# A change to a kernel

A Trainium2 kernel in raw Bass. Each change is traced through the code before it is run; then its result is given, and at the end why.

## The inputs

From the reference program:

~~~python
D_MODEL = 1024
BATCH = 1
SEQ = 512
DEPTH = 1
GRID_W = 64
CTX_LEN = 256
N_HEADS = 8
N_KV_HEADS = 2
HEAD_DIM = 64
GQA_GROUP = N_HEADS // N_KV_HEADS
ATT_WIDTH = N_HEADS * HEAD_DIM
KV_WIDTH = N_KV_HEADS * HEAD_DIM
CONV_WIDTH = D_MODEL - ATT_WIDTH
CONV_GROUPS = 8
CONV_K = 3
WINDOW = 128
BLOCK = 128
ROPE_THETA = 10000.0
N_EXPERTS = 16
EC_CAPACITY_FACTOR = 2
D_EXPERT = 1024
EPS = 1e-6
IN_WIDTH = ATT_WIDTH + 2 * KV_WIDTH + 3 * CONV_WIDTH
SPLIT_POINTS = [ATT_WIDTH, ATT_WIDTH + KV_WIDTH, ATT_WIDTH + 2 * KV_WIDTH,
                ATT_WIDTH + 2 * KV_WIDTH + CONV_WIDTH, ATT_WIDTH + 2 * KV_WIDTH + 2 * CONV_WIDTH]
DEPTH_2 = 2
N_MIXERS = 2
N_POOL_LAYERS = (DEPTH_2 + 1) // 2
N_MLA_LAYERS = DEPTH_2 // 2
POOL_WINDOWS = (2, 4, 8, 16)
N_POOL_GROUPS = len(POOL_WINDOWS)
POOL_GROUP = D_MODEL // N_POOL_GROUPS
N_HEADS_2 = D_MODEL // 128
QK_NOPE = 128
QK_ROPE = 64
QK_HEAD = QK_NOPE + QK_ROPE
V_HEAD = 128
Q_LORA = 3 * D_MODEL // 4
Q_BLOCK = 128
def setup_inputs(seed=0):
    out = dict(first_inputs(seed))
    for name, value in second_inputs(seed + 1).items():
        if name != "x":
            out[name + "_2"] = value
    return out
def setup_inputs(seed=0):
    import zlib
    import numpy as np
    out = dict(_drawn_inputs(seed))
    spreads = {}
    factors = {'ctx': 3.254,
     'b_ada': 4.1,
     'sink': 8.0,
     'g_ffn': 2.806,
     'mla_q_norm_2': 8.0,
     'mla_kv_norm_2': 7.184,
     'mla_q_head_norm_2': 8.0,
     'mla_k_head_norm_2': 8.0}
    for name, (base, spread) in spreads.items():
        noise = np.random.default_rng([zlib.crc32(name.encode()), seed]).standard_normal(out[name].shape)
        drawn = base * np.exp(spread * noise) if base else spread * noise
        out[name] = __import__('jax').numpy.asarray(drawn.astype(out[name].dtype))
    for name, factor in factors.items():
        out[name] = (out[name] * factor).astype(out[name].dtype)
    return out
~~~

## The kernel

This version passes the check below. Parts that the changes do not touch are left out, as marked.

~~~python
from contextlib import ExitStack
import numpy as np
import concourse.bass as bass
from concourse import mybir
F32 = mybir.dt.float32
F32R = mybir.dt.float32r
I32 = mybir.dt.int32
ALU = mybir.AluOpType
ACT = mybir.ActivationFunctionType
AX_X = mybir.AxisListType.X
P = 128
T = 512
C = 256
D = 1024
KD = D // P
H, HD = 8, 64
NB = T // P
# ... lines 18 to 22 left out
MH, NOPE, ROPE = 8, 128, 64
# ... lines 24 to 27 left out
WIDE = HALF_KF * P
# ... lines 29 to 33 left out
COL, NCOLS = {}, 0
for _n, _k in _names:
    COL[_n] = (NCOLS, _k)
    NCOLS += _k
_tables = [("ident", P), ("turn", P), ("lower", H), ("one_row", 15), ("two_rows", 14), ("slot", SLOTS), ("inv_freq", 1), ("rcount", 15)]
TAB, NTAB = {}, 0
# ... lines 40 to 48 left out
    first, rest, before, low = [], [], [], []
# ... lines 50 to 59 left out
def shape_tables():
# ... lines 61 to 85 left out
    window = np.concatenate([zero, zero, ahead, zero, behind, zero, zero, zero, behind], 1).astype(np.float32)
# ... lines 87 to 90 left out
    rope = np.concatenate([np.tile(np.cos(ang).T, (4, 1)), np.tile(np.sin(ang).T, (4, 1))], 1).astype(np.float32)
# ... lines 92 to 96 left out
def build(nc, A, out):
    st = ExitStack()
    with st:
        def sem(name):
            return st.enter_context(nc.semaphore(name))
        base = 16512
        def place(name, shape, dt, at):
            return nc.alloc_sbuf_tensor_at(name, shape, dt, offset=base + at)
        def up(n):
            return (n + 31) // 32 * 32
        KB = 1024
        TILE = T * 4
        X0, HH, HL, G = 0, 16 * KB, 32 * KB, 48 * KB
        ST = G + KF * 2 * TILE
        WH = ST + STAGE * WIDE * 4
        WL = WH + 2 * WIDE * 4
        TM = WL + 2 * WIDE * 4
        CO = TM + 11 * TILE
        x = place("x", [P, KD, T], F32, X0)
        hH = place("hH", [P, KD, T], F32R, HH)
        hL = place("hL", [P, KD, T], F32R, HL)
# ... lines 118 to 121 left out
        rstd = place("rstd", [P, T], F32, TM + TILE)
        ssq = place("ssq", [P, T], F32, TM + 2 * TILE)
        sq = place("sq", [P, 2, T], F32, TM + 3 * TILE)
        hraw = place("hraw", [P, 2, T], F32, TM + 5 * TILE)
        sg = place("sg", [P, 2, T], F32, TM + 7 * TILE)
        gf = place("gf", [P, 2, T], F32, TM + 9 * TILE)
        cols = place("cols", [P, NCOLS], F32, CO)
        tabs = place("tabs", [P, NTAB], F32, CO + up(NCOLS * 4))
        c2 = CO + up(NCOLS * 4) + up(NTAB * 4)
        ones = place("ones", [P, P], F32, c2)
        eps = place("eps", [P, 1], F32, c2 + 512)
        mod = place("mod", [P, 64], F32, c2 + 544)
        gain1 = place("gain1", [P, 3 * KD], F32, c2 + 544 + 256)
        stat = place("stat", [P, 64], F32, c2 + 544 + 256 + 96)
        qstat = place("qstat", [P, 64], F32, c2 + 1152)
        assert base + c2 + 1152 + 256 <= 229368, base + c2 + 1408
        ctx = place("ctx", [P, KD, C], F32, G)
        cH = place("cH", [P, KD, C], F32R, G + 8 * KB)
        cL = place("cL", [P, KD, C], F32R, G + 16 * KB)
        PT = place("PT", [P, 2, 5, T], F32, G)
        adaw = place("adaw", [P, 4, 1024], F32, G + 24 * KB)
# ... lines 143 to 148 stand in the diff
        window_first = place("window_first", [P, C + 2 * P], F32, G + 54 * KB)
        vT = place("vT", [P, T + C], F32, G + 67 * KB)
        V = place("V", [P, 6, P], F32, G + 70 * KB)
        conv = place("conv", [P, 4, T], F32, G + 73 * KB)
        rope = place("rope", [P, 2, T], F32, G + 81 * KB)
        window = place("window", [P, C + 3 * P], F32, G + 85 * KB)
        catH, catL = hH, hL
        ring = place("ring", [P, 2 * RING, 1024], F32, G + 24 * KB)
        xt = place("xt", [P, NB, D], F32, G)
# ... lines 158 to 160 left out
        xs = place("xs", [P, D], F32, G + 16 * KB)
# ... lines 162 to 203 left out
        V2 = place("V2", [P, NB, D], F32, HL)
        prob2 = place("prob2", [P, 4, T], F32, TM + 7 * TILE)
        cmask = place("cmask", [P, T], F32, TM + 6 * TILE)
# ... lines 207 to 211 left out
        pb = [pair[i // 2][:, 512 * (i % 2):512 * (i % 2) + 512] for i in range(8)]
        def col(name, k=0):
            return cols[:, COL[name][0] + k:COL[name][0] + k + 1]
        def tab(name, n=None):
# ... lines 216 to 226 stand in the diff
        out_taken = sem("out_taken")
        sq_done, ssq_done, norm_summed = sem("sq_done"), sem("ssq_done"), sem("norm_summed")
        std_done, rstd_done = sem("std_done"), sem("rstd_done")
        x_normed, rstd_both = sem("x_normed"), sem("rstd_both")
        h_raw, h_hi, h_lo = sem("h_raw"), sem("h_hi"), sem("h_lo")
# ... lines 232 to 238 left out
        p_turned, pt_act, pt_fifth, pv_done = sem("p_turned"), sem("pt_act"), sem("pt_fifth"), sem("pv_done")
        kz_cleared, kz_ready, window_loaded = sem("kz_cleared"), sem("kz_ready"), sem("window_loaded")
        att_hi, att_lo = sem("att_hi"), sem("att_lo")
        logits_summed, wr_scaled, shift_summed, shift_copied = sem("logits_summed"), sem("wr_scaled"), sem("shift_summed"), sem("shift_copied")
# ... lines 243 to 261 left out
        W_IN, W_OUT, FFN1A = 0, 18, 26
# ... lines 263 to 283 left out
        T_MQ = T_MIN + 9
        T_MOUT = T_MQ + 12
        T_FFN2B = T_MOUT + KD
        NX, NCTX, NH2, NFIN, N1A, NMA, N2A, N1B, NMB, NKL, NQL, N2B = range(12)
        KT = [KD] * 9 + [KKV, KQ, KD]
        WID = [T, C] + [T] * 10
# ... lines 290 to 292 left out
        IS_SPLIT = [q not in (NH2, N1A) for q in range(12)]
        FOLDED = [q in (NH2, NFIN, N1A, NMA, N2A, N1B, NMB, NQL, N2B) for q in range(12)]
        RAW0 = [sum(k for r, k in enumerate(KT[:q]) if not FOLDED[r]) for q in range(12)]
        HI0 = [sum(k for r, k in enumerate(KT[:q]) if r not in (NH2, N1A)) for q in range(12)]
        LO0 = [sum(k for r, k in enumerate(KT[:q]) if IS_SPLIT[r]) for q in range(12)]
# ... lines 298 to 304 left out
        def bank(tile):
            return 2 * (tile % 2)
# ... lines 307 to 324 left out
        def shifted(n, it, by=4):
            return n if it is None else it * by + n
        S2 = (6, 7, 0, 1)
# ... lines 328 to 334 stand in the diff
        rstd_of[NCTX] = sg[:, 0, :]
        rstd_of[NKL] = rstd_q[:, :]
        rstd_of[NQL] = rstd_q[:, :]
        both_gains, final_squared = stat[:, 56:64], stat[:, 48:56]
        LAST = (PAIRS - 1) * 24
        kv_tiles = {n: [4, 5] + list(range(keys(n)[0] // P, keys(n)[1] // P)) for n in range(NB)}
# ... lines 341 to 343 left out
        def _(sp):
            sp.dma_start(cols[:, :], A["cols"]).then_inc(cols_loaded, 16)
            def ada(a):
                if 4 <= a < 20:
# ... lines 348 to 354 stand in the diff
                if n >= STAGE:
                    sp.wait_ge(strip_lo, shifted(n - STAGE + 1, it))
                sp.dma_start(stage[:, n % STAGE, 0:width[n]], src).then_inc(strip_landed[n % STAGE], 16)
            def ffn_tiles(n0, f, it):
                for j in range(2):
                    g = j if it is None else it * 2 + j
                    strip(n0 + 2 * j, A["gate"][f][g], it)
                    strip(n0 + 2 * j + 1, A["up"][f][g], it)
            def ffn(n0, f, start=0):
                down = A["down"][f]
                with sp.Fori(start, KF // 2) as i:
                    ffn_tiles(n0, f, i)
                d0 = n0 + 2 * KF
                with sp.Fori(0, KD // 2) as i:
# ... lines 369 to 405 stand in the diff
            for d in range(8, RING):
                experts(d, 0)
            with sp.Fori(0, PAIRS - 1) as i:
                for d in range(24):
                    sp.wait_ge(exp_used, i * 24 + (d + 1))
                    experts((d + RING) % 24, i + (d + RING) // 24)
            for d in range(8):
                sp.wait_ge(exp_used, LAST + d + 1)
                experts(d + RING, PAIRS - 1)
            for d in range(4):
                sp.wait_ge(exp_used, LAST + RING + d + 1)
                sp.dma_start(ring[:, 2 * d:2 * d + 2, :], A["experts"][PAIRS - 1, 20 + d].rearrange("p (e f) -> p e f", e=2)).then_inc(exp_landed[d], 16)
# ... lines 418 to 459 left out
        def _(act):
            def hi(n, it=None):
                if n >= N_STRIPS:
                    return
                landed = 16 * (n // STAGE + 1)
                act.wait_ge(strip_landed[n % STAGE], shifted(landed, it, 16))
                if FFN1A <= n < FFN1A + 2:
                    act.wait_ge(exp_used, LAST + 18)
                elif FFN1A + 2 <= n < FFN1A + 4 and it is None:
                    act.wait_ge(strip_used, FFN1A)
                elif n >= 2:
                    act.wait_ge(strip_used, shifted(n - 1, it))
                act.activation(halves(n)[0], stage[:, n % STAGE, 0:width[n]], ACT.Copy).then_inc(strip_hi, 1)
# ... lines 473 to 476 left out
            def root(q, features, at=6):
                act.wait_ge(norm_summed, q + 1)
                act.wait_ge(ones_set, 2)
                if q:
                    act.wait_ge(rstd_done, q)
                act.activation(std[:, 0:WID[q]], pb[at][:, 0:WID[q]], ACT.Sqrt, bias=eps[:, 0:1], scale=1.0 / features)\
                   .then_inc(std_done, 1)
            def norm_hi(q, dst, shift=None):
                for k in range(KT[q]):
                    act.wait_ge(h_raw, RAW0[q] + k + 1)
                    src = hraw[:, (RAW0[q] + k) % 2, 0:WID[q]]
                    if shift is None:
                        ins = act.activation(dst[:, k, :], src, ACT.Copy)
                    else:
                        ins = act.activation(dst[:, k, :], src, ACT.Identity, bias=mod[:, shift + k:shift + k + 1])
                    ins.then_inc(h_hi, 1)
            def prepare(q, k, src, gain, it=None):
# ... lines 494 to 497 left out
                scale = cols[:, a + k:a + k + 1] if it is None else cols[:, bass.ds(it * 2 + (a + k), 1)]
                dst = (nH if q == NQL else hH)[:, g, :]
                act.activation(dst, src[:, g, :], ACT.Copy, scale=scale).then_inc(h_hi, 1)
            def ffn(n0, t0, f, q):
                def inner(tile, it):
# ... lines 503 to 505 left out
                    dst = gH[:, tile, :] if it is None else gH[:, it * 2 + tile, :]
# ... lines 507 to 526 left out
                def added(m, it):
# ... lines 528 to 530 left out
                    else:
                        act.wait_ge(ssq_done, shifted(SS0[q1] + m, it, 2) if m or it is not None else SS0[q1])
                        src = x[:, m, :] if it is None else x[:, it * 2 + m, :]
                        act.activation(sq[:, (SQ0[q1] + m) % 2, :], src, ACT.Square).then_inc(sq_done, 1)
                def down(e, it):
                    hi(d0 + e + 2, it)
                    hi(d0 + e + 3, it)
                    if q1 < 12:
                        added(e // 2, it)
                    hi(d0 + e + 4, it)
                    hi(d0 + e + 5, it)
                    if q1 < 12:
                        added(e // 2 + 1, it)
                with act.Fori(0, KD // 2 - 1) as i:
                    down(0, i)
# ... lines 546 to 570 stand in the diff
                act.activation(catH[:, 4 + k, :], conv[:, k, :], ACT.Copy).then_inc(cat_hi, 1)
            def att_exp(u):
                lo_, hi_ = keys(UNITS[u][0])
                act.wait_ge(bias_ready, u + 1)
                p = prob[:, u % 4, 0:C + hi_ - lo_ + 1]
                act.activation(p, p, ACT.Exp, bias=stat[:, 16 + u % 4:17 + u % 4], scale=SCALE1,
                               accum_out=stat[:, 20 + u % 4:21 + u % 4]).then_inc(exp_done, 1)
            def att_turned(u):
                n, a, j = UNITS[u]
                act.wait_ge(p_turned, u + 1)
                if n and a == j == 0:
                    act.wait_ge(pv_done, n)
                if len(kv_tiles[n]) == 5:
                    act.activation(PT[:, j, 4, a * P:(a + 1) * P], pb[5][:, 0:P], ACT.Copy).then_inc(pt_fifth, 1)
                act.activation(PT[:, j, 0:4, a * P:(a + 1) * P],
                               pb[4 + 2 * (u % 2)][:, :].rearrange("p (k q) -> p k q", k=4), ACT.Copy).then_inc(pt_act, 1)
# ... lines 587 to 800 left out
        def _(pe):
            def three(ps, lhs, rhs, first, last):
                (lh, ll), (rh, rl) = lhs, rhs
                pe.matmul(ps, lh, rh, start=first, stop=False)
                pe.matmul(ps, lh, rl, start=False, stop=False)
                return pe.matmul(ps, ll, rh, start=False, stop=last)
            def weights(n, c, w=P):
                high, low = halves(n)
                return high[:, c:c + w], low[:, c:c + w]
            def norm_sum(q, at=6):
                pe.wait_ge(ssq_done, SS0[q] + KT[q] + 1)
                if q:
                    pe.wait_ge(std_done, q)
                else:
                    pe.wait_ge(ones_set, 2)
                pe.matmul(pb[at][:, 0:WID[q]], ones[:, :], ssq[:, 0:WID[q]], start=True, stop=True).then_inc(norm_summed, 1)
            def whole(n, tile, kt, high, low, lows_of=None, heads_of=None):
                pe.wait_ge(strip_lo, n + 1)
                pe.wait_ge(out_taken, tile - 1)
                for k in range(kt):
                    if lows_of is not None:
                        pe.wait_ge(h_lo, lows_of + k + 1)
                    if heads_of is not None:
                        pe.wait_ge(att_lo, heads_of + k + 1)
                    mm = three(pb[bank(tile)][:, :], weights(n, k * P), (high[:, k, :], low[:, k, :]), k == 0, k == kt - 1)
                mm.then_inc(strip_used, 1)
            def mod_sum(b):
                pe.wait_ge(ada_added, 8 * (b - 1))
                pe.wait_ge(mod_ready, b)
                for m in range(KD):
                    mm = pe.matmul(pb[7][:, 8 * b + m:8 * b + m + 1], acc[:, b % 2, m * P:(m + 1) * P], ones[:, 0:1], start=True, stop=True)
# ... lines 832 to 874 stand in the diff
                        mm = pe.transpose(pb[4 + i // 4][:, (i % 4) * P:(i % 4 + 1) * P], vT[:, i * P:(i + 1) * P], tab("ident"))
                        if i in (3, 5):
                            mm.then_inc(v_turned, 1)
            def att_scores(u):
                n, a, j = UNITS[u]
                lo_, hi_ = keys(n)
                if u < 2:
                    pe.wait_ge(out_taken, 18)
                    pe.wait_ge(rope_done, 5)
                    pe.wait_ge(kz_cleared, 2)
                else:
                    pe.wait_ge(masked, u - 1)
                q = qT[:, a, n * P:(n + 1) * P]
                pe.matmul(pb[2 * j][:, 0:C], q, kZ[:, j, T:T + C], start=True, stop=True)
# ... lines 889 to 892 left out
            def att_turn(u):
# ... lines 894 to 897 left out
                for k in range(tiles):
# ... lines 899 to 901 left out
                    dst = pb[4 + 2 * (u % 2)][:, k * P:(k + 1) * P] if k < 4 else pb[5][:, 0:P]
                    mm = pe.transpose(dst, prob[:, u % 4, k * P:(k + 1) * P], tab("ident"))
                mm.then_inc(p_turned, 1)
            def att_values(n):
# ... lines 906 to 912 stand in the diff
                for k, v in enumerate(kv_tiles[n]):
                    for j in range(2):
                        mm = pe.matmul(pb[7][64 * j:64 * j + 64, :], V[:, v, 64 * j:64 * j + 64], PT[:, j, k, :],
                                       start=(k == 0), stop=(k == tiles - 1))
                mm.then_inc(pv_done, 1)
            def mixed_out(s, features):
                pe.wait_ge(strip_lo, W_OUT + s + 1)
                pe.wait_ge(cat_lo, 4)
                pe.wait_ge(masked, 31 + s)
                for k in features:
                    mm = three(pb[bank(T_OUT + s)][:, :], weights(W_OUT + s, k * P), (catH[:, k, :], catL[:, k, :]), k == 4, k == 3)
# ... lines 924 to 951 left out
            for s in range(2):
                mixed_out(s, range(4)).then_inc(strip_used, 1)
            for s in range(2, KD):
                whole(W_OUT + s, T_OUT + s, KD, catH, catL)
                logit_part(s - 2)
                turn_x(s - 2)
            for k in (KD - 2, KD - 1):
                logit_part(k)
                if k == KD - 1:
                    pe.wait_ge(ssq_done, SS0[NH2] + KD + 1)
                    for i in range(NB):
# ... lines 963 to 968 stand in the diff
            mm.then_inc(aff_turned, 1)
            pe.wait_ge(top_step, 20)
            for i in range(NB):
# ... lines 972 to 1335 left out
        def _(dve):
            def lo(n, it=None):
                if n >= N_STRIPS:
                    return
                dve.wait_ge(strip_hi, shifted(n + 1, it))
                w = width[n]
                high, low = halves(n)
                dve.tensor_tensor(low, stage[:, n % STAGE, 0:w], high, ALU.subtract).then_inc(strip_lo, 1)
            def clear(q):
                if q:
                    dve.wait_ge(norm_summed, q)
                dve.memset(ssq[:, :], 0.0).then_inc(ssq_done, 1)
            def add(q, k, it=None, src=None):
                dve.wait_ge(sq_done, shifted(SQ0[q] + k + 1, it, 2))
                dve.wait_ge(ssq_done, shifted(SS0[q] + k + 1, it, 2))
                w = WID[q]
                dve.tensor_tensor(ssq[:, 0:w], ssq[:, 0:w], sq[:, (SQ0[q] + k) % 2, 0:w] if src is None else src, ALU.add).then_inc(ssq_done, 1)
# ... lines 1353 to 1355 left out
            def norm_low(q, src, gain, high, low, shift=None):
                w = WID[q]
                dve.wait_ge(rstd_done, q + 1)
                for k in range(KT[q] + 1):
                    if k < KT[q]:
                        if q or k >= 2:
                            dve.wait_ge(h_hi, HI0[q] + max(k - 1, 0))
                            dve.wait_ge(h_lo, LO0[q] + (max(k - 1, 0) if low is not None else 0))
                        dve.scalar_tensor_tensor(out=hraw[:, (RAW0[q] + k) % 2, 0:w], in0=src[:, k, :], scalar=gain(k),
                                                 in1=rstd_of[q][:, 0:w], op0=ALU.mult, op1=ALU.mult).then_inc(h_raw, 1)
                    if k and low is not None:
                        dve.wait_ge(h_hi, HI0[q] + k)
                        raw = hraw[:, (RAW0[q] + k - 1) % 2, 0:w]
                        if shift is None:
                            ins = dve.tensor_tensor(low[:, k - 1, :], raw, high[:, k - 1, :], ALU.subtract)
                        else:
                            ins = dve.scalar_tensor_tensor(out=low[:, k - 1, :], in0=raw, scalar=mod[:, shift + k - 1:shift + k],
                                                           in1=high[:, k - 1, :], op0=ALU.add, op1=ALU.subtract)
                        ins.then_inc(h_lo, 1)
            def lowered(q, k, src, gain, it=None):
                g = k if it is None else it * 2 + k
                a = COL[gain][0]
                scale = cols[:, a + k:a + k + 1] if it is None else cols[:, bass.ds(it * 2 + (a + k), 1)]
# ... lines 1379 to 1382 left out
            def ada(a):
                b, k = divmod(a, KD)
                dve.wait_ge(ada_landed[a % 4], 16 * (a // 4 + 1))
                if k == 0 and b >= 4:
                    dve.wait_ge(mod_summed, b - 1)
                w, v = adaw[:, a % 4, :], stat[:, k:k + 1]
                if k == 0:
                    dve.wait_ge(cond_ready, 1)
                    dve.tensor_scalar(acc[:, b % 2, :], w, v, None, ALU.mult).then_inc(ada_added, 1)
                else:
                    dve.wait_ge(ada_added, a - 16)
                    dve.scalar_tensor_tensor(out=acc[:, b % 2, :], in0=w, scalar=v, in1=acc[:, b % 2, :],
                                             op0=ALU.mult, op1=ALU.add).then_inc(ada_added, 1)
            def mod_take(b):
                dve.wait_ge(mod_summed, b + 1)
                bias = cols[:, COL["b_ada"][0] + 8 * b:COL["b_ada"][0] + 8 * b + 8]
                dve.tensor_tensor(mod[:, 8 * b:8 * b + 8], pb[7][:, 8 * b:8 * b + 8], bias, ALU.add).then_inc(mod_ready, 1)
            def mod_gain(dst, scale_col, g, need):
                dve.wait_ge(mod_ready, need)
                dve.scalar_tensor_tensor(out=gain1[:, dst:dst + 8], in0=mod[:, scale_col:scale_col + 8], scalar=1.0,
                                         in1=cols[:, COL[g][0]:COL[g][0] + 8], op0=ALU.add, op1=ALU.mult).then_inc(gain_ready, 1)
            dve.wait_ge(cols_loaded, 16)
# ... lines 1405 to 1418 stand in the diff
                dve.tensor_tensor(mod[:, at:at + 16], pb[7][:, j:32:2], bias, ALU.add).then_inc(mod_ready, 1)
# ... lines 1420 to 1428 stand in the diff
                    dve.wait_ge(rope_done, r0)
# ... lines 1430 to 1466 stand in the diff
                        dve.wait_ge(conv_part, 3 * i + 1)
                        dve.scalar_tensor_tensor(out=y[:, 1:T], in0=u[:, 0:T - 1], scalar=w3[0], in1=y[:, 1:T],
                                                 op0=ALU.mult, op1=ALU.add).then_inc(conv_part, 1)
                        dve.wait_ge(conv_part, 3 * i + 2)
                        dve.scalar_tensor_tensor(out=y[:, 0:T - 1], in0=u[:, 1:T], scalar=w3[2], in1=y[:, 0:T - 1],
                                                 op0=ALU.mult, op1=ALU.add).then_inc(conv_part, 1)
# ... lines 1473 to 1493 stand in the diff
                    scale_probs(u - 1, att_probs(u - 1))
                    return
                n, a, j = UNITS[u]
                w = C + keys(n)[1] - keys(n)[0]
# ... lines 1498 to 1501 left out
                else:
                    dve.wait_ge(window_loaded, 32)
                dve.tensor_copy(prob[:, u % 4, w:w + 1], stat[:, 48 + head:49 + head])
                dve.wait_ge(scored, u + 1)
                dve.tensor_tensor_reduce(prob[:, u % 4, 0:w], pair[j][:, 0:w], (window if n else window_first)[:, 0:w], 1.0, -3e38,
                                         ALU.add, ALU.max, m2).then_inc(masked, 1)
# ... lines 1508 to 1532 left out
            def residual(n0, t0, q, gain, after=None):
                clear(q)
                for s in range(KD):
                    if n0 + s + 2 != FFN1A and n0 + s + 1 != FFN1A:
                        lo(n0 + s + 2)
                    dve.wait_ge(strip_used, n0 + s + 1)
                    ps = pb[bank(t0 + s)][:, :]
                    dve.scalar_tensor_tensor(out=x[:, s, :], in0=ps, scalar=gain(s), in1=x[:, s, :], op0=ALU.mult, op1=ALU.add)\
                       .then_inc(out_taken, 1)
                    if s:
                        add(q, s - 1)
                        if after:
                            lowered(q, s - 1, x, after)
                add(q, KD - 1)
                if after:
                    lowered(q, KD - 1, x, after)
            dve.wait_ge(wr_loaded, 16)
            dve.wait_ge(gain_ready, 5)
# ... lines 1551 to 1556 stand in the diff
                dve.wait_ge(strip_used, W_OUT + s + 1)
                dve.scalar_tensor_tensor(out=x[:, s, :], in0=pb[bank(T_OUT + s)][:, :], scalar=mod[:, 16 + s:17 + s], in1=x[:, s, :],
# ... lines 1559 to 1564 stand in the diff
            dve.wait_ge(std_done, NH2 + 1)
            dve.reciprocal(stat[:, 20:24], stat[:, 16:20]).then_inc(rstd_done, 1)
            dve.wait_ge(rstd_done, NH2 + 1)
            dve.wait_ge(logits_summed, 1)
            dve.wait_ge(shift_copied, 1)
            for i in range(NB):
                dve.scalar_tensor_tensor(out=af[:, i, :], in0=pb[5][:, i * E:(i + 1) * E], scalar=stat[:, 20 + i:21 + i], in1=shift_row[:, :],
                                         op0=ALU.mult, op1=ALU.add).then_inc(logits_done, 1)
# ... lines 1573 to 1588 left out
            dve.wait_ge(top_step, 17)
            dve.tensor_scalar(work[:, 1, :], work[:, 0, :], 0.0, None, ALU.is_lt).then_inc(top_step, 1)
            dve.wait_ge(top_step, 18)
# ... lines 1592 to 1597 stand in the diff
            final_gain = cols[:, COL["g_final"][0]:COL["g_final"][0] + KD]
            dve.tensor_tensor(final_squared, final_gain, final_gain, ALU.mult).then_inc(gain_ready, 1)
            dve.tensor_tensor(both_gains, cols[:, COL["g_final"][0]:COL["g_final"][0] + KD],
                              cols[:, COL["ffn1a"][0]:COL["ffn1a"][0] + KD], ALU.mult).then_inc(gain_ready, 1)
            def picks(it, p, weighted):
                for k in range(NB):
                    for j in range(2):
                        e = slice(2 * p + j, 2 * p + j + 1) if it is None else bass.ds(it * 2 + (2 * p + j), 1)
                        o = (pickg if weighted else pick)[:, k, 64 * j:64 * j + 64]
                        if weighted:
                            ins = dve.tensor_scalar(o, tab("slot"), posT[:, k, e], af[:, k, e], ALU.is_equal, ALU.mult)
                        else:
                            ins = dve.tensor_scalar(o, tab("slot"), posT[:, k, e], stat[:, 20 + k:21 + k], ALU.is_equal, ALU.mult)
                ins.then_inc(pickg_ready if weighted else pick_ready, 1)
# ... lines 1612 to 1614 left out
            def tokens_turned(it, p):
                dve.wait_ge(xs_turned, count(it, p, 2, 2))
                for k in range(4):
                    ins = dve.tensor_scalar(xsT[:, 4 + k, :], pb[3][:, k * P:(k + 1) * P], gain1[:, 20 + k:21 + k], mod[:, 28 + k:29 + k],
# ... lines 1619 to 1957 left out
        for part in (1, 2, 0):
# ... lines 1959 to 1983 left out
    tabs, window, causal, rope, select = shape_tables()
# ... lines 1985 to 1990 left out
        "w_in": strips(a["w_in"][0][:, cols_in]),
        "w_out": strips(a["w_out"][0][rows_out]),
# ... lines 1993 to 2018 left out
~~~

## The check

Each version is built for the chip and then run in the instruction-level simulator with its race detector on. The run must end, and the outputs must be finite and agree with the reference within bounds. A version can fail by a data race, a semaphore race, a deadlock, NaN or inf, wrong values, a read of memory that it has not written, or a refusal by the build. The simulator fills memory that was never written with NaN and refuses most reads of bytes that still belong to an earlier tile.

## Change 1, to the kernel above

~~~diff
--- before.py
+++ after.py
@@ -143,6 +143,9 @@
         prob = place("prob", [P, 4, 648], F32, G + 24 * KB)
         acc = place("acc", [P, 2, 1024], F32, G + 40 * KB)
         mod_row = place("mod_row", [2, 2048], F32, G + 48 * KB)
+        xn_low, xn_high = place("xn_low", [P, 4, T], F32, G + 56 * KB), place("xn_high", [P, 4, T], F32, G + 73 * KB)
+        gate_w = place("gate_w", [P, 2, 1024], F32, G + 16 * KB)
+        gate_acc = place("gate_acc", [P, 1024], F32, TM + 7 * TILE)
         qT = place("qT", [P, 4, T], F32, G + 56 * KB)
         kT = place("kT", [P, T], F32, G + 64 * KB)
         kZ = place("kZ", [P, 2, T + C], F32, G + 48 * KB)
@@ -216,11 +219,14 @@
             a, k = TAB[name]
             return tabs[:, a:a + (n or k)]
         cols_loaded = sem("cols_loaded")
-        small_loaded, x_loaded, ctx_loaded = sem("small_loaded"), sem("x_loaded"), sem("ctx_loaded")
+        tabs_loaded, rope_loaded = sem("tabs_loaded"), sem("rope_loaded")
+        x_loaded, ctx_loaded = [sem(f"x_loaded{k}") for k in range(KD)], sem("ctx_loaded")
+        xn_done = sem("xn_done")
+        gate_landed = [sem("gate_landed0"), sem("gate_landed1")]
         ones_set = sem("ones_set")
         ada_landed = [sem(f"ada_landed{i}") for i in range(4)]
         cond_ready, ada_used, ada_added = sem("cond_ready"), sem("ada_used"), sem("ada_added")
-        mod_rowed = sem("mod_rowed")
+        mod_rowed, mod_rowed_last = sem("mod_rowed"), sem("mod_rowed_last")
         mod_summed, mod_ready, gain_ready = sem("mod_summed"), sem("mod_ready"), sem("gain_ready")
         strip_landed = [sem(f"strip_landed{i}") for i in range(STAGE)]
         strip_hi, strip_lo, strip_used = sem("strip_hi"), sem("strip_lo"), sem("strip_used")
@@ -328,7 +334,18 @@
         LAG1, LAG = 3, 3
         POOL_BANKS = ((1, 3, 4, 5), (0, 2, 6, 7))
         POOL_STRIP = (2, 3, 1, 0)
-        ROT_AT = {1: 0, 3: 1, 4: 2, 5: 3, 6: 4}
+        SEQ = [2, 3, 4, 0, 1] + list(range(5, 18))
+        K_AT, V_AT, Q_AT = 3, 4, {0: 0, 1: 1, 2: 2, 5: 3}
+        ROT_AT = {2: 0, 3: 1, 4: 2, 5: 3, 6: 4}
+        ROT_Q = [0, 1, 2, None, 3]
+        ADA_AT = [0, 0, 1, 1, 2, 1, 1, 0, 2, 3, 1, 2, 3, 1, 2, 3, 1, 0]
+        ADA_TO = [sum(ADA_AT[:s]) for s in range(19)]
+        GATE_AT = [0, 1, 1, 1, 1, 2, 2, 0]
+        SUM_AT = {10: 2, 14: 3, 17: 4}
+        def by_copy(s):
+            return s in Q_AT or s == V_AT or (s >= 6 and s % 3 == 0)
+        def xn(k):
+            return xn_low[:, k, :] if k < 4 else xn_high[:, k - 4, :]
         def b_units(u):
             return min(max(u - 8, 0), 16)
         rstd_of = [rstd[:, :]] * 12
@@ -348,7 +365,7 @@
                     sp.wait_ge(ada_used, a - 3)
                 elif a >= 20:
                     sp.wait_ge(ada_added, a - 19)
-                k, b = (a // 2, a % 2) if a < 16 else (a % 8, a // 8)
+                b, k = divmod(a, KD)
                 sp.dma_start(adaw[:, a % 4, :], A["w_ada"][k * P:k * P + P, b * 1024:b * 1024 + 1024])\
                   .then_inc(ada_landed[a % 4], 16)
             def strip(n, src, it=None):
@@ -369,37 +386,53 @@
                     for j in range(4):
                         strip(d0 + j, down[i * 4 + j], i)
             for a in range(16):
+                if 2 <= a < 10:
+                    sp.dma_start(x[:, a - 2, :], A["x"][:, (a - 2) * T:(a - 1) * T]).then_inc(x_loaded[a - 2], 16)
                 ada(a)
-                if a == 3:
-                    sp.dma_start(x[:, :, :], A["x"].rearrange("p (k t) -> p k t", k=KD)).then_inc(x_loaded, 16)
-                    sp.dma_start(tabs[:, :], A["tabs"][:, 0:NTAB]).then_inc(small_loaded, 16)
-                if a == 7:
-                    strip(W_IN, A["w_in"][0])
-                    strip(W_IN + 1, A["w_in"][1])
                 if a == 9:
-                    sp.dma_start(ctx[:, :, :], A["ctx"].rearrange("p (k t) -> p k t", k=KD)).then_inc(ctx_loaded, 16)
-            sp.dma_start(rope[:, :, :], A["rope"].rearrange("p (k t) -> p k t", k=2)).then_inc(small_loaded, 16)
+                    sp.dma_start(tabs[:, :], A["tabs"][:, 0:NTAB]).then_inc(tabs_loaded, 16)
+            strip(W_IN, A["w_in"][SEQ[0]])
+            strip(W_IN + 1, A["w_in"][SEQ[1]])
+            sp.dma_start(ctx[:, :, :], A["ctx"].rearrange("p (k t) -> p k t", k=KD)).then_inc(ctx_loaded, 16)
+            strip(W_IN + 2, A["w_in"][SEQ[2]])
+            strip(W_IN + 3, A["w_in"][SEQ[3]])
+            for a in range(16, 20):
+                ada(a)
+            sp.dma_start(rope[:, :, :], A["rope"].rearrange("p (k t) -> p k t", k=2)).then_inc(rope_loaded, 16)
             sp.dma_start(wr[:, :, :], A["w_router"].rearrange("p (k e) -> p k e", k=KD)).then_inc(wr_loaded, 16)
-            for n in range(18):
-                if n == 6:
-                    sp.wait_ge(mod_summed, 2)
-                    sp.dma_start(window[:, :], A["window"][:, 0:C + 3 * P]).then_inc(window_loaded, 16)
-                    sp.dma_start(window_first[:, :], A["window"][:, C + 3 * P:2 * C + 5 * P]).then_inc(window_loaded, 16)
-                if n >= 2:
-                    strip(W_IN + n, A["w_in"][n])
-                if n < 16:
-                    ada(16 + 2 * n)
-                    ada(17 + 2 * n)
-            for n in range(8):
-                strip(W_OUT + n, A["w_out"][n])
+            sp.wait_ge(mod_summed, 2)
+            sp.dma_start(window[:, :], A["window"][:, 0:C + 3 * P]).then_inc(window_loaded, 16)
+            sp.dma_start(window_first[:, :], A["window"][:, C + 3 * P:2 * C + 5 * P]).then_inc(window_loaded, 16)
+            def strip_after(s):
+                if s + 6 < 18:
+                    strip(W_IN + s + 6, A["w_in"][SEQ[s + 6]])
+                else:
+                    strip(W_OUT + s - 12, A["w_out"][s - 12])
+            def gate_tile(j):
+                if j >= 2:
+                    sp.wait_ge(ada_added, 24 + j - 1)
+                sp.dma_start(gate_w[:, j % 2, :], A["w_ada"][j * P:j * P + P, 5 * 1024:6 * 1024]).then_inc(gate_landed[j % 2], 16)
+            for s in range(18):
+                if s >= 0:
+                    strip_after(s)
+                for t in range(ADA_TO[s], ADA_TO[s + 1]):
+                    if t + 4 < 24:
+                        ada(16 + t + 4)
+            sp.wait_ge(pv_done, NB)
+            gate_tile(0)
+            gate_tile(1)
+            strip_after(18)
+            gate_tile(2)
+            strip_after(19)
             def experts(d, it):
                 w = 2 * (d % RING)
                 sp.dma_start(ring[:, w:w + 2, :], A["experts"][it, d].rearrange("p (e f) -> p e f", e=2)).then_inc(exp_landed[d % RING], 16)
-            sp.wait_ge(pv_done, NB)
             sp.wait_ge(pt_act, 32)
             sp.wait_ge(att_lo, NB)
             sp.wait_ge(cat_lo, 4)
             for d in range(8):
+                if d < 5:
+                    gate_tile(3 + d)
                 experts(d, 0)
             sp.wait_ge(strip_lo, FFN1A)
             sp.wait_ge(strip_used, FFN1A)
@@ -546,25 +579,46 @@
                 down(2 * KD - 4, None)
             act.wait_ge(cols_loaded, 16)
             act.activation(stat[:, 0:16], cols[:, 0:16], ACT.Silu).then_inc(cond_ready, 1)
-            act.wait_ge(x_loaded, 16)
             for k in range(KD):
+                act.wait_ge(x_loaded[k], 16)
                 square(NX, k, x[:, k, :])
+            root(NX, D)
+            act.wait_ge(ada_used, 8)
+            for half in range(2):
+                act.activation(mod_row[:, half * 512:(half + 1) * 512], pb[half][0:2, :], ACT.Copy).then_inc(mod_rowed, 1)
+            hi(0)
+            hi(1)
+            act.wait_ge(ada_used, 16)
+            act.activation(mod_row[:, 1024:1536], pb[2][0:2, :], ACT.Copy).then_inc(mod_rowed, 1)
+            act.wait_ge(mod_ready, 2)
+            act.wait_ge(gain_ready, 4)
+            for k in range(KD):
+                act.wait_ge(xn_done, k + 1)
+                act.activation(hH[:, k, :], xn(k), ACT.Identity, bias=mod[:, k:k + 1], scale=gain1[:, k:k + 1]).then_inc(h_hi, 1)
             act.wait_ge(ctx_loaded, 16)
             for k in range(KD):
                 square(NCTX, k, ctx[:, k, :])
-            root(NX, D)
-            hi(0)
-            hi(1)
-            act.wait_ge(small_loaded, 32)
-            for half in range(4):
-                act.wait_ge(ada_used, 15 + half // 2)
-                act.activation(mod_row[:, half * 512:(half + 1) * 512], pb[half][0:2, :], ACT.Copy).then_inc(mod_rowed, 1)
-            root(NCTX, D)
-            act.wait_ge(mod_ready, 2)
-            norm_hi(NX, hH, shift=0)
-            norm_hi(NCTX, cH, shift=48)
+            def copy_out(s):
+                if not by_copy(s):
+                    return
+                act.wait_ge(strip_used, s + 1)
+                act.wait_ge(out_taken, s)
+                ps = pb[bank(s)][:, :]
+                if s == V_AT:
+                    act.activation(vT[:, 0:T], ps, ACT.Copy)
+                    ins = act.activation(vT[:, T:T + C], pb[bank(s) + 1][:, 0:C], ACT.Copy)
+                elif s in Q_AT:
+                    ins = act.activation(qT[:, Q_AT[s], :], ps, ACT.Copy)
+                else:
+                    ins = act.activation(sg[:, 0, :], ps, ACT.Copy)
+                ins.then_inc(out_taken, 1)
             for s in range(18):
                 hi(s + 2)
+                copy_out(s)
+                if s == 0:
+                    root(NCTX, D)
+                if s == 1:
+                    norm_hi(NCTX, cH, shift=48)
             act.wait_ge(strip_used, 18)
             for k in range(4):
                 act.wait_ge(out_taken, 9 + 3 * k)
@@ -832,43 +886,54 @@
                 mm.then_inc(mod_summed, 1)
             pe.wait_ge(cond_ready, 1)
             for a in range(16):
-                k, b = a // 2, a % 2
+                b, k = divmod(a, KD)
                 pe.wait_ge(ada_landed[a % 4], 16 * (a // 4 + 1))
                 for half in range(2):
                     mm = pe.matmul(pb[2 * b + half][0:2, :], stat[:, k:k + 9:8], adaw[:, a % 4, half * 512:(half + 1) * 512],
                                    start=(k == 0), stop=(k == KD - 1))
                 mm.then_inc(ada_used, 1)
-                if a == 11:
+                if a == 9:
                     norm_sum(NX)
-            norm_sum(NCTX)
+            pe.wait_ge(tabs_loaded, 16)
             for m in range(2 * KD):
-                if m % 4 == 0:
+                if m % 4 == 0 and m < 12:
                     pe.wait_ge(mod_rowed, m // 4 + 1)
+                if m == 12:
+                    pe.wait_ge(mod_rowed_last, 1)
                 mm = pe.transpose(pb[7][:, 2 * m:2 * m + 2], mod_row[:, m * P:(m + 1) * P], tab("ident", 2)[0:2, :])
             mm.then_inc(mod_summed, 2)
-            for s in range(18):
+            def feature(s, k):
+                pe.wait_ge(h_lo, LO0[NX] + k + 1)
+                if k == 0:
+                    pe.wait_ge(strip_lo, s + 1)
+                return three(pb[bank(s)][:, :], weights(s, k * P), (hH[:, k, :], hL[:, k, :]), k == 0, k == KD - 1)
+            for k in range(6):
+                feature(0, k)
+                feature(1, k)
+            for s in range(2):
+                feature(s, 6)
+                feature(s, 7).then_inc(strip_used, 1)
+            norm_sum(NCTX)
+            for s in range(2, 18):
                 pe.wait_ge(strip_lo, s + 1)
-                if s >= 2:
-                    pe.wait_ge(out_taken, s - 1)
+                pe.wait_ge(out_taken, s - 1)
                 for k in range(KD):
-                    if s == 0:
-                        pe.wait_ge(h_lo, LO0[NX] + k + 1)
                     mm = three(pb[bank(s)][:, :], weights(s, k * P), (hH[:, k, :], hL[:, k, :]), k == 0, k == KD - 1)
-                if s < 2:
+                if s in (K_AT, V_AT):
                     for k in range(KD):
-                        if s == 0:
+                        if s == K_AT:
                             pe.wait_ge(h_lo, LO0[NCTX] + k + 1)
                         mm = three(pb[bank(s) + 1][:, 0:C], weights(s, k * P), (cH[:, k, :], cL[:, k, :]), k == 0, k == KD - 1)
                 mm.then_inc(strip_used, 1)
                 if s in ROT_AT:
                     r = ROT_AT[s]
-                    src = kT[:, 0:T] if r == 0 else qT[:, r - 1, :]
+                    src = kT[:, 0:T] if r == K_AT else qT[:, ROT_Q[r], :]
                     pe.wait_ge(out_taken, s)
                     if r >= 2:
                         pe.wait_ge(rope_done, r - 1)
                     pe.matmul(pb[4 + r % 2][:, :], tab("turn"), src, start=True, stop=True).then_inc(turned, 1)
-                if s in (4, 8, 12, 16):
-                    mod_sum(1 + s // 4)
+                if s in SUM_AT:
+                    mod_sum(SUM_AT[s])
                 if s == 9:
                     pe.wait_ge(rope_done, 5)
                     for i in range(6):
@@ -906,7 +971,7 @@
                 pe.wait_ge(pt_act, 8 * n + 8)
                 pe.wait_ge(v_ready, 2)
                 if n == 0:
-                    pe.wait_ge(mod_ready, 6)
+                    pe.wait_ge(mod_ready, 5)
                 else:
                     pe.wait_ge(att_lo, n)
                 tiles = len(kv_tiles[n])
@@ -963,6 +1028,11 @@
                         mm = pe.matmul(pb[7][:, i:i + 1], ssq[:, i * P:(i + 1) * P], ones[:, 0:1], start=True, stop=True)
                     mm.then_inc(norm_summed, 1)
                 turn_x(k)
+            pe.wait_ge(ada_added, 32)
+            pe.wait_ge(shift_copied, 1)
+            for m in range(KD):
+                mm = pe.matmul(pb[3][:, m:m + 1], gate_acc[:, m * P:(m + 1) * P], ones[:, 0:1], start=True, stop=True)
+            mm.then_inc(mod_summed, 1)
             pe.wait_ge(aff_ready, NB)
             for i in range(NB):
                 mm = pe.transpose(pb[5][0:E, i * P:(i + 1) * P], af[:, i, :], tab("ident"))
@@ -1405,14 +1475,18 @@
             sink = cols[:, COL["sink"][0]:COL["sink"][0] + H]
             dve.tensor_scalar(stat[:, 40:48], sink, -1.0, None, ALU.mult).then_inc(gain_ready, 1)
             dve.tensor_scalar(stat[:, 48:56], sink, 1.0 / SCALE1, None, ALU.mult).then_inc(gain_ready, 1)
-            for q in (NX, NCTX):
-                clear(q)
-                for k in range(KD):
-                    add(q, k)
+            clear(NX)
+            for k in range(KD):
+                add(NX, k)
+            clear(NCTX)
             invert(NX)
+            dve.wait_ge(rstd_done, NX + 1)
+            for k in range(KD):
+                dve.tensor_tensor(xn(k), x[:, k, :], rstd[:, :], ALU.mult).then_inc(xn_done, 1)
             lo(0)
             lo(1)
-            dve.wait_ge(small_loaded, 32)
+            dve.wait_ge(ada_used, 16)
+            dve.tensor_copy(mod_row[:, 1536:2048], pb[3][0:2, :]).then_inc(mod_rowed_last, 1)
             dve.wait_ge(mod_summed, 2)
             bias = cols[:, COL["b_ada"][0]:COL["b_ada"][0] + 16]
             for j, at in ((0, 0), (1, 48)):
@@ -1420,9 +1494,24 @@
             mod_gain(0, 8, "g_mix", 2)
             mod_gain(8, 56, "g_mix", 2)
             dve.wait_ge(gain_ready, 4)
-            norm_low(NX, x, lambda k: gain1[:, k:k + 1], hH, hL, shift=0)
+            dve.wait_ge(xn_done, KD)
+            for k in range(KD + 1):
+                if k < KD:
+                    if k >= 2:
+                        dve.wait_ge(h_lo, LO0[NX] + k - 1)
+                    dve.tensor_scalar(hraw[:, (RAW0[NX] + k) % 2, :], xn(k), gain1[:, k:k + 1], mod[:, k:k + 1], ALU.mult, ALU.add)\
+                       .then_inc(h_raw, 1)
+                if k:
+                    dve.wait_ge(h_hi, HI0[NX] + k)
+                    dve.wait_ge(h_raw, RAW0[NX] + k)
+                    dve.tensor_tensor(hL[:, k - 1, :], hraw[:, (RAW0[NX] + k - 1) % 2, :], hH[:, k - 1, :], ALU.subtract).then_inc(h_lo, 1)
+            for k in range(KD):
+                add(NCTX, k)
+            lo(2)
             invert(NCTX)
+            lo(3)
             norm_low(NCTX, ctx, lambda k: gain1[:, 8 + k:9 + k], cH, cL, shift=48)
+            dve.wait_ge(rope_loaded, 16)
             def rope_finish(dst, rot, sine, cosine, tmp, r0):
                 dve.wait_ge(turned, r0 + 1)
                 if r0:
@@ -1430,37 +1519,26 @@
                 dve.tensor_tensor(tmp, rot, sine, ALU.mult).then_inc(rope_part, 1)
                 dve.tensor_tensor(dst, dst, cosine, ALU.mult).then_inc(rope_part, 1)
                 dve.wait_ge(rope_part, 2 * r0 + 2)
-                if r0 == 0:
+                if r0 == K_AT:
                     dve.tensor_tensor(kZ[0:64, 0, 0:T], dst[0:64, :], tmp[0:64, :], ALU.add).then_inc(kz_ready, 1)
                     dve.tensor_tensor(kZ[64:128, 1, 0:T], dst[64:128, :], tmp[64:128, :], ALU.add).then_inc(rope_done, 1)
                 else:
                     dve.tensor_tensor(dst, dst, tmp, ALU.add).then_inc(rope_done, 1)
-            for s in range(18):
-                if s < 16:
-                    ada(16 + 2 * s)
-                    ada(17 + 2 * s)
-                lo(s + 2)
-                dve.wait_ge(strip_used, s + 1)
+            for s in range(2, 18):
+                if not by_copy(s):
+                    dve.wait_ge(strip_used, s + 1)
+                    dve.wait_ge(out_taken, s)
                 ps = pb[bank(s)][:, :]
-                if s < 2:
-                    dst = (kT, vT)[s]
-                    dve.tensor_copy(dst[:, 0:T], ps)
-                    if s == 0:
-                        dve.wait_ge(kz_cleared, 2)
-                        dve.tensor_copy(kZ[0:64, 0, T:T + C], pb[bank(s) + 1][0:64, 0:C])
-                        dve.tensor_copy(kZ[64:128, 1, T:T + C], pb[bank(s) + 1][64:128, 0:C]).then_inc(out_taken, 1)
-                    else:
-                        dve.tensor_copy(vT[:, T:T + C], pb[bank(s) + 1][:, 0:C]).then_inc(out_taken, 1)
-                elif s < 6:
-                    dve.tensor_copy(qT[:, s - 2, :], ps).then_inc(out_taken, 1)
-                else:
+                if s == K_AT:
+                    dve.tensor_copy(kT[:, 0:T], ps)
+                    dve.wait_ge(kz_cleared, 2)
+                    dve.tensor_copy(kZ[0:64, 0, T:T + C], pb[bank(s) + 1][0:64, 0:C])
+                    dve.tensor_copy(kZ[64:128, 1, T:T + C], pb[bank(s) + 1][64:128, 0:C]).then_inc(out_taken, 1)
+                elif not by_copy(s):
                     i, part = divmod(s - 6, 3)
                     w3 = [cols[:, COL["conv_w"][0] + 3 * i + j:COL["conv_w"][0] + 3 * i + j + 1] for j in range(3)]
                     y, u = gf[:, 0, :], sg[:, 1, :]
-                    if part == 0:
-                        dve.tensor_copy(sg[:, 0, :], ps).then_inc(out_taken, 1)
-                    elif part == 1:
-                        dve.wait_ge(out_taken, s)
+                    if part == 1:
                         dve.tensor_tensor(u, ps, sg[:, 0, :], ALU.mult).then_inc(out_taken, 1)
                         dve.wait_ge(out_taken, s + 1)
                         dve.tensor_scalar(y, u, w3[1], None, ALU.mult).then_inc(conv_part, 1)
@@ -1473,21 +1551,24 @@
                     else:
                         dve.wait_ge(conv_part, 3 * i + 3)
                         dve.tensor_tensor(conv[:, i, :], ps, y, ALU.mult).then_inc(out_taken, 1)
+                lo(s + 2)
                 if s - 1 in ROT_AT:
                     r = ROT_AT[s - 1]
-                    rope_finish(kT[:, 0:T] if r == 0 else qT[:, r - 1, :], pb[4 + r % 2][:, :], rope[:, 1, :], rope[:, 0, :],
+                    rope_finish(kT[:, 0:T] if r == K_AT else qT[:, ROT_Q[r], :], pb[4 + r % 2][:, :], rope[:, 1, :], rope[:, 0, :],
                                 gf[:, 1, :], r)
-                if s in (6, 10, 14):
-                    mod_take(s // 4 + 1)
+                if s in (12, 16):
+                    mod_take(s // 4 - 1)
+                for t in range(ADA_TO[s], ADA_TO[s + 1]):
+                    ada(16 + t)
                 if s == 11:
                     dve.wait_ge(v_turned, 2)
                     dve.tensor_copy(V[:, 0:4, :], pb[4][:, :].rearrange("p (k d) -> p k d", k=4)).then_inc(v_ready, 1)
                     dve.tensor_copy(V[:, 4:6, :], pb[5][:, 0:C].rearrange("p (k d) -> p k d", k=2)).then_inc(v_ready, 1)
-            mod_take(5)
-            mod_gain(16, 32, "g_ffn", 6)
             for k in range(4):
                 dve.wait_ge(cat_hi, k + 1)
                 dve.tensor_tensor(catL[:, 4 + k, :], conv[:, k, :], catH[:, 4 + k, :], ALU.subtract).then_inc(cat_lo, 1)
+            mod_take(4)
+            mod_gain(16, 32, "g_ffn", 5)
             def att_soft(u):
                 if u == len(UNITS):
                     invert_sum(u - 1)
@@ -1551,6 +1632,15 @@
             dve.tensor_tensor(wr_gain[:, :, :], wr[:, :, :], gain1[:, 16:24].unsqueeze(2).broadcast_to([P, KD, E]), ALU.mult).then_inc(wr_scaled, 1)
             dve.tensor_tensor(wr_shift[:, :, :], wr[:, :, :], mod[:, 24:32].unsqueeze(2).broadcast_to([P, KD, E]), ALU.mult).then_inc(wr_scaled, 1)
             clear(NH2)
+            def gate_ada(j):
+                dve.wait_ge(gate_landed[j % 2], 16 * (j // 2 + 1))
+                w, v = gate_w[:, j % 2, :], stat[:, j:j + 1]
+                if j == 0:
+                    dve.tensor_scalar(gate_acc[:, :], w, v, None, ALU.mult).then_inc(ada_added, 1)
+                else:
+                    dve.wait_ge(ada_added, 24 + j)
+                    dve.scalar_tensor_tensor(out=gate_acc[:, :], in0=w, scalar=v, in1=gate_acc[:, :], op0=ALU.mult, op1=ALU.add)\
+                       .then_inc(ada_added, 1)
             for s in range(KD):
                 if W_OUT + s + 2 < FFN1A:
                     lo(W_OUT + s + 2)
@@ -1559,6 +1649,8 @@
                                          op0=ALU.mult, op1=ALU.add).then_inc(out_taken, 1)
                 if s:
                     add(NH2, s - 1)
+                for j in range(sum(GATE_AT[:s]), sum(GATE_AT[:s + 1])):
+                    gate_ada(j)
             dve.wait_ge(shift_summed, 1)
             dve.tensor_copy(shift_row[:, :], pb[3][:, 0:E]).then_inc(shift_copied, 1)
             add(NH2, KD - 1)
@@ -1592,6 +1684,8 @@
             dve.tensor_tensor_scan(scan[:, :], work[:, 1, :], work[:, 1, :], 0.0, ALU.add, ALU.max).then_inc(top_step, 1)
             dve.wait_ge(top_step, 19)
             dve.tensor_tensor(pos[:, :], scan[:, :], work[:, 1, :], ALU.mult).then_inc(top_step, 1)
+            dve.wait_ge(mod_summed, 6)
+            dve.tensor_tensor(mod[:, 40:48], pb[3][:, 0:KD], cols[:, COL["b_ada"][0] + 40:COL["b_ada"][0] + 48], ALU.add).then_inc(mod_ready, 1)
             dve.wait_ge(pos_turned, 1)
             dve.tensor_copy(posT[:, :, :], pb[5][:, 0:NB * E].rearrange("p (i e) -> p i e", i=NB)).then_inc(posT_ready, 1)
             dve.wait_ge(posT_ready, 1)
~~~

### Trace

1. Hunks in order.
 - Buffers: adds `xn_low` (G+56 KB), `xn_high` (G+73 KB), `gate_w` (G+16 KB) and `gate_acc` (TM+7*TILE).
 - Semaphores: `small_loaded` is split, `x_loaded` becomes eight, and `xn_done`, `gate_landed` and `mod_rowed_last` are new.
 - Tables: `SEQ`, `ROT_AT`, `ADA_TO`, `GATE_AT`, `SUM_AT`, `by_copy`.
 - SP: `ada` goes block by block. x tiles are interleaved with it. The strip issue order is new, and so are the gate tiles.
 - ACT: squares, `mod_row` copies, direct hH, `copy_out`, and a later context norm.
 - PE: ada banks by block, `mod_rowed_last`, `feature` for strips 0 and 1, rotation and `mod_sum` places, `mod_ready` 5, gate sums in pb[3].
 - DVE: xn, hraw and hL, the s loop from 2, `mod_take` places, `gate_ada`, and the last mod block.

2. Buffers. xn_low covers G+56..64 KB, the bytes of qT. xn_high covers G+73..81 KB, the bytes of conv. Can `copy_out(0)` write qT while xn is still read? It waits `strip_used` 1. That follows `feature(0,7)`, which waited h_lo 8, and that comes after DVE's last read of xn and after every ACT h_hi. Ordered. conv is first written at s=8, later still.

3. gate_w covers G+16..24 KB, over PT's tail (PT is 20 KB from G) and over cL. `sp.wait_ge(pv_done, NB)` stands before `gate_tile(0)`, so the PT reads are over, and cL was read at s=3 and s=4. Slot reuse for j=2 waits ada_added 25, and gate_ada(0) raises it from 24 to 25. For j=7 the wait is 30, raised by gate_ada(5). Whether hidden placements or hidden attention statistics touch G+20 KB, sg or stat[:,0:8] in that phase is not printed.

4. First ada phase. a=0..7 write pb[0] and pb[1], and a=8..15 write pb[2] and pb[3]. ACT copies pb[0] and pb[1] after ada_used 8 while PE writes other banks. After 16, ACT takes pb[2] and DVE takes pb[3], different banks. PE transposes m=0,4,8 behind mod_rowed 1,2,3 and m=12 behind `mod_rowed_last`. At a=9 `norm_sum(NX)` needs all eight x tiles. SP issued x[7] before ada(9), and ada(13) needs only ada_used 10, so no cycle forms.

5. hH and hL. gain_ready reaches 4 (two sink operations, two `mod_gain`). For k=2 DVE reuses hraw slot 0 after h_lo 1, which is the subtraction for k=0. For k=7 it waits h_lo 6. The subtraction waits h_hi k and h_raw k. RAW0[NCTX]=8 and LO0[NCTX]=8 still agree with eight increments each.

6. Context norm. PE `norm_sum(NCTX)` follows strip 1. DVE adds, then lo(2) waits strip_hi 3. ACT `hi(2)` needs strip_used 1, which is already reached. ACT `root(NCTX)` after `copy_out(0)` feeds `invert(NCTX)`. lo(3) needs `hi(3)`, behind strip_used 2. `norm_hi(NCTX)` then pairs with `norm_low`. This part advances if strips 2 and 3 are loaded.

7. Ada blocks 2 to 4. ADA_TO = 0,0,0,1,2,4,5,6,6,8,11,12,14,17,18,20,23,24,24. Block 2 ends at s=8 (8 tiles) and `mod_sum(2)` is at s=10. Block 3 passes 16 in s=12 and is summed at s=14. Block 4 reaches 24 in s=16 and is summed at s=17. t=16 needs mod_summed 3, given at PE s=10. The counts fit.

8. Rotations. s=2,3,4 turn q0,q1,q2. s=5 has r=3, so it turns kT. s=6 has r=4, so ROT_Q[4]=3. Each source is covered by `pe.wait_ge(out_taken, s)`.

9. SP strips. Is every strip number from 0 to 25 issued? Before the loop stand `strip(W_IN)`, `W_IN + 1`, `W_IN + 2` and `W_IN + 3`, which are strips 0, 1, 2, 3. Then come ada(16..19), rope, wr and the windows, with no strip. In the loop `strip_after(s)` issues `strip(W_IN + s + 6, ...)`. At s=0 that is strip 6, at s=1 strip 7, at s=11 strip 17. At s=12 it is W_OUT+0=18, at s=17 it is 23, and the calls with 18 and 19 give 24 and 25. The loop is `range(18)` with `if s >= 0`, so no trip has s=-2 or -1. The removed loop issued `W_IN + n` for every n from 2 to 17. Nothing now issues strips 4 and 5.

10. Can another strip satisfy the waits for strip 4? ACT at loop s=2 runs `hi(4)`, waiting on strip_landed[4 % STAGE] for 16*(4//STAGE+1). Strips 0..3 in that slot give at most 16*(4//STAGE), one transfer short. The next strip for the same slot is 4+STAGE, and `strip` makes it wait `strip_lo` for 5. strip_lo 5 is raised only by lo(4), which waits strip_hi 5, raised by `hi(4)`.

11. Does the cycle depend on the hidden STAGE? With STAGE=4, hi(4) needs strip_landed[0]=32. Strip 8 would give it but needs strip_lo 5. SP may issue strips 6 and 7 (needing strip_lo 3 and 4) and then stops at 8. With STAGE=6, hi(4) needs strip_landed[4]=16. Strip 10 would give it and also waits strip_lo 5. With STAGE=3, strip 7 would serve slot 1 and waits strip_lo 5. With STAGE=2, strip 6 already waits strip_lo 5. Every value closes the same ring.

12. Effect on the other queues. ACT stops in hi(4), ahead of `copy_out(2)`. The Trainium skill's PSUM page states that ScalarE's queue is strict FIFO, so nothing behind it frees the wait. out_taken stays at 2. DVE at s=2 runs `lo(4)` and waits strip_hi 5. PE can finish the matmuls of strip 3 but then waits out_taken 3. SP waits strip_lo 5. No listed increment breaks this.

13. Weighing. The waits through strip 3, the overlays and the mod counts close where printed. Hidden placements leave only possible later faults, which the run does not reach. The missing transfers of strips 4 and 5 stop every schedule early in the input projection. The forecast is a deadlock.

Verdict before the run: it deadlocks (chance of passing: 3 in 100).

### Result

The version deadlocked.

~~~text
DeadlockException: Deadlock detected!
simulate(): machine quiescent with 11 timeline(s) still parked — deadlock:
  Core 0: SP waits for DVE, DVE waits for ACT, ACT waits for SP.
  The program has branches, so an instruction said to be still to come may never run.
  Core 0: SP is stuck at I-210 (DMACopy, kernel.py:374): strip_lo (Sem133) is 4 and must be >= 5. DVE I-7777 (TensorTensor, kernel.py:1413) would add 1, but DVE is stuck at it; 142 more instructions would add to it.
  Core 0: DVE is stuck at I-7777 (TensorTensor, kernel.py:1413): strip_hi (Sem132) is 4 and must be >= 5. ACT I-1107 (Activation, kernel.py:505) would add 1, but comes 1 instruction after I-1106, where ACT is stuck; 138 more instructions would add to it.
  Core 0: ACT is stuck at I-1106 (EventSemaphore, just before kernel.py:505): strip_landed0 (Sem128) is 16 and must be >= 32. SP I-210 (DMACopy, kernel.py:374) would add 16, but SP is stuck at it; 22 more instructions would add to it.
  Core 0: PL is stuck at I-996 (TensorCopy, kernel.py:488): band_loaded (Sem224) is 0 and must be >= 16. SP I-647 (DMACopy, kernel.py:456) would add 16, but comes 187 instructions after I-210, where SP is stuck.
  Core 0: PE is stuck at I-2973 (Matmult, kernel.py:934): out_taken (Sem135) is 2 and must be >= 3. ACT I-1110 (Activation, kernel.py:611) would add 1, but comes 3 instructions afte
~~~

## Trying a fix

Steps 9 to 11 found this fault. The message shows `strip_landed0` at 16, needing 32 for `hi(4)`, and SP needing `strip_lo` 5, so STAGE is 4 and SP stands at strip 8. A repair must issue strips 4 and 5 before strip 6.

~~~diff
--- before.py
+++ after.py
@@ -413,7 +413,8 @@
                     sp.wait_ge(ada_added, 24 + j - 1)
                 sp.dma_start(gate_w[:, j % 2, :], A["w_ada"][j * P:j * P + P, 5 * 1024:6 * 1024]).then_inc(gate_landed[j % 2], 16)
+            strip_after(-2)
+            strip_after(-1)
             for s in range(18):
-                if s >= 0:
-                    strip_after(s)
+                strip_after(s)
                 for t in range(ADA_TO[s], ADA_TO[s + 1]):
                     if t + 4 < 24:
~~~

The two calls give strips 4 and 5, which wait `strip_lo` 1 and 2, raised by `lo(0)` and `lo(1)` before the context norm. Strip 8 then finds `strip_lo` 5, because `hi(4)` sees 32. The ada, rotation and output counts close as printed. What remains is a fault that the deadlock hid: the gate tiles read `stat[:, 0:8]` after attention and use G+16 KB and `sg`, where left-out lines may write. Chance of passing: 82 in 100.

The patched version passed the check.

The run confirms the missing transfers. The try said that a fault hidden by the deadlock remained; that was a doubt about left-out lines, and the check found no such fault. The patched version was not run on a chip. The patch cures the fault and gives up no overlap or part of the change. The sentence before the patch, that a repair "must issue strips 4 and 5 before strip 6", is too strict. Strips 6 and 7 wait only for `strip_lo` 3 and 4, so strip 4 is needed before strip 8, and strip 5 before strip 9.

## Why change 1 failed

The rule that decides the case comes from the code's own waits: a count whose increment lies behind the wait never arrives. Before the change, `strip(W_IN + n, A["w_in"][n])` under `if n >= 2` in `for n in range(18)` issued each strip from 2 to 17, so the waits of `hi` for those strips had their transfers. The same waits would hang a chip (not run). The Trainium skill's page on debugging hangs lists unsatisfiable semaphore waits as a cause.

The trace in hindsight. The forecast of a deadlock was right. Step 9 decided it by listing every issued strip number, and steps 10 to 12 closed the ring. Step 11 worked around the left-out STAGE by trying several values; the message fits its STAGE = 4 case. Step 3 left doubts about hidden placements. The deadlock comes before the gate tiles and settles nothing there, while the patched version, which keeps them, passed the simulator's check. No second fault was named.

To carry over. When a change replaces one loop of DMA issues by explicit calls plus an offset loop, list every transfer number issued and compare the list with the numbers the consumers wait for. Then follow the first missing number through the waits that recycle its slot.
